# A change to a kernel

A Trainium2 kernel in raw Bass. Each change is traced through the code before it is run; then its result is given, and at the end why.

## The inputs

From the reference program:

~~~python
D_MODEL = 1024
BATCH = 1
SEQ = 512
DEPTH = 1
CHUNK = 64
N_HEADS = D_MODEL // 128
HEAD_DIM = 64
ATT_W = N_HEADS * HEAD_DIM
Q_BLOCK = 128
CONV_C = D_MODEL // 2
CONV_K = 31
PEER_HEADS = 8
PEER_DK = 128
PEER_DHALF = PEER_DK // 2
N_KEYS = 128
N_EXPERTS = N_KEYS * N_KEYS
PEER_TOPK = 16
PEER_BLOCK = 128
ALPHA = (2.0 * DEPTH) ** 0.25
BETA = (8.0 * DEPTH) ** -0.25
LN_EPS = 1e-5
SPLIT_SIZES = (ATT_W, ATT_W, ATT_W, N_HEADS, CONV_C, CONV_C, D_MODEL, D_MODEL)
IN_WIDTH = int(sum(SPLIT_SIZES))
kernel_name = "hybrid_fox_conformer_peer_block"
_drawn_inputs = setup_inputs
def setup_inputs(seed: int = 0) -> dict:
    key = jax.random.key(seed)
    ks = jax.random.split(key, 24)
    f32 = jnp.float32
    nrm = lambda k, shp: jax.random.normal(k, shp, f32)
    L, D = DEPTH, D_MODEL
    return {
        "x": nrm(ks[0], (BATCH, SEQ, D)),
        "c": nrm(ks[1], (BATCH, D)),
        "w_mod": nrm(ks[2], (L, D, 6 * D)) * (0.5 * D ** -0.5),
        "b_mod": nrm(ks[3], (L, 6 * D)) * 0.02,
        "w_in": nrm(ks[4], (L, D, IN_WIDTH)) * D ** -0.5,
        "b_f": jax.random.uniform(ks[5], (L, N_HEADS), f32, 1.0, 5.0),
        "conv_w": nrm(ks[6], (L, CONV_K, CONV_C)) * CONV_K ** -0.5,
        "conv_b": nrm(ks[7], (L, CONV_C)) * 0.02,
        "conv_ln_g": 1.0 + 0.02 * nrm(ks[8], (L, CONV_C)),
        "conv_ln_b": 0.02 * nrm(ks[9], (L, CONV_C)),
        "w_attn_out": nrm(ks[10], (L, ATT_W, D)) * (ATT_W ** -0.5 * BETA),
        "w_conv_out": nrm(ks[11], (L, CONV_C, D)) * (CONV_C ** -0.5 * BETA),
        "w_out": nrm(ks[12], (L, D, D)) * (D ** -0.5 * BETA),
        "ln1_g": 1.0 + 0.02 * nrm(ks[13], (L, D)),
        "ln1_b": 0.02 * nrm(ks[14], (L, D)),
        "peer_wq": nrm(ks[15], (L, D, PEER_HEADS * PEER_DK)) * D ** -0.5,
        "peer_sub_keys": nrm(ks[16], (L, 2, N_KEYS, PEER_DHALF)) * PEER_DHALF ** -0.5,
        "peer_u": nrm(ks[17], (L, N_EXPERTS, D)) * D ** -0.5,
        "peer_v": nrm(ks[18], (L, N_EXPERTS, D)) * BETA,
        "ln2_g": 1.0 + 0.02 * nrm(ks[19], (L, D)),
        "ln2_b": 0.02 * nrm(ks[20], (L, D)),
    }
def setup_inputs(seed=0):
    import zlib
    import numpy as np
    out = dict(_drawn_inputs(seed))
    spreads = {}
    factors = {'conv_b': 3.061, 'conv_ln_g': 3.967, 'conv_ln_b': 4.261, 'ln2_g': 2.835, 'ln2_b': 2.949}
    for name, (base, spread) in spreads.items():
        noise = np.random.default_rng([zlib.crc32(name.encode()), seed]).standard_normal(out[name].shape)
        drawn = base * np.exp(spread * noise) if base else spread * noise
        out[name] = __import__('jax').numpy.asarray(drawn.astype(out[name].dtype))
    for name, factor in factors.items():
        out[name] = (out[name] * factor).astype(out[name].dtype)
    return out
~~~

## The kernel

This version passes the check below. Parts that the changes do not touch are left out, as marked.

~~~python
from contextlib import ExitStack
import concourse.bass as bass
from concourse import mybir
F32 = mybir.dt.float32
F32R = mybir.dt.float32r
I32 = mybir.dt.int32
U32 = mybir.dt.uint32
ALU = mybir.AluOpType
ACT = mybir.ActivationFunctionType
AX = mybir.AxisListType.X
P = 128
D = 1024
T = 512
KD = D // P
TT = T // P
HEADS = 8
DH = 64
AW = HEADS * DH
AT = AW // P
CC = 512
CT = CC // P
TAPS = 31
PH = 8
NK = 128
TOPK = 16
MODT = 6 * D // P
EPS = 1e-5
ALPHA = 2.0 ** 0.25
NEG = -3.0e38
HALF = D // 2
C0, V0, F0, Q0, K0, G0 = 0, 8, 12, 13, 17, 21
# ... lines 32 to 41 stand in the diff
    elif _n >= Y0:
        STREAM.append(("mod", _n - Y0 + 24))
AT_STREAM = {e: s for s, e in enumerate(STREAM)}
TAPS_AHEAD = 5
RECTS = [[(0, 1, 0, 4), (1, 1, 0, 2), (2, 2, 0, 1)],
# ... lines 47 to 50 left out
LISTED = [pair for part in PAIRS for pair in part]
# ... lines 52 to 55 left out
assert all(LISTED.index((i, j)) < n for n, (a, b) in enumerate(LISTED)
# ... lines 57 to 73 left out
QUAD = 32
# ... lines 75 to 94 left out
ZEROS = 16
W_GROUP = BESIDE - 2
V_GROUP = W_GROUP + 1
ROW_GROUP = NG - 4
# ... lines 99 to 105 stand in the diff
        def sb(name, shape, dt, kb):
            return nc.alloc_sbuf_tensor_at(name, shape, dt, offset=base + int(kb * KB))
        def sem(name):
            return ctx.enter_context(nc.semaphore(name))
        bank = [ctx.enter_context(nc.psum_tensor(f"bank{i}", [P, 512], F32)) for i in range(8)]
        act_hi = sb("act_hi", [P, KD, T], F32R, 0)
        act_lo = sb("act_lo", [P, KD, T], F32R, 16)
        raw = sb("raw", [P, RAW, D], F32, 32)
        whi = sb("whi", [P, SPL, D], F32R, 48)
        wlo = sb("wlo", [P, SPL, D], F32R, 60)
        whi0 = sb("whi0", [P, D], F32R, 141)
        wlo0 = sb("wlo0", [P, D], F32R, 145)
        xres = sb("xres", [P, TT, D], F32, 72)
        prob = sb("prob", [P, 1280], F32, 72)
        probT = sb("probT", [P, TT, T], F32, 77)
        qa = sb("qa", [DH + 2, HEADS, T], F32, 88)
        ka = sb("ka", [DH + 2, HEADS, T], F32, 104)
        att_hi = sb("att_hi", [P, AT, T], F32R, 88)
        att_lo = sb("att_lo", [P, AT, T], F32R, 96)
        cvn_hi = sb("cvn_hi", [P, CT, T], F32R, 104)
        cvn_lo = sb("cvn_lo", [P, CT, T], F32R, 112)
        vals = sb("vals", [P, TT, AW], F32, 120)
        sg = sb("sg", [P, 2, T], F32, 128)
        rows1 = sb("rows1", [P, 3, D], F32, 120)
        hc = sb("hc", [P, CT, T + TAPS - 1], F32, 132)
        conv = sb("conv", [P, CT, T], F32, 141)
        ga = sb("ga", [P, KD, T], F32, 149)
        gb = sb("gb", [P, KD, T], F32, 165)
        xn = sb("xn", [P, TT, D], F32, 149)
        uraw = sb("uraw", [P, KD, T], F32, 165)
# ... lines 136 to 141 stand in the diff
        x2s = sb("x2s", [P, D], F32, 100)
        sc2 = sb("sc2", [P, 2 * PH, NK], F32, 112)
        stage = sb("stage", [P, 2, NK, TB], F32, 120)
        eq = sb("eq", [P, 2, TOPK * NCAND], F32, 192)
# ... lines 146 to 149 left out
        zeros = sb("zeros", [P, HALF], F32, 132)
        ring = sb("ring", [P, RING, D], F32, 152)
        acc = sb("acc", [P, TT, D], F32, 184)
        gring = sb("gring", [P, 2, NTB, 4, TB], F32, 72)
        wf = sb("wf", [P, 2, TN], F32, 84)
        vhi = sb("vhi", [P, VR, HALF], F32R, 104)
        vlo = sb("vlo", [P, VR, HALF], F32R, 112)
# ... lines 157 to 179 left out
        ident = small("ident", [P, P], F32)
        iota = small("iota", [P, NK], F32)
        consts = small("consts", [P, P], F32)
        modc = small("modc", [P, MODT], F32)
        bmod = small("bmod", [P, MODT], F32)
# ... lines 185 to 198 left out
        mask = sb("mask", [P, T], F32, 85.5)
# ... lines 200 to 210 left out
        cand, ecand = cand_all[:, 0:PH], cand_all[:, PH:2 * PH]
        cand2 = sb("cand2", [P, PH, NCAND], F32, 188)
        gates_flat = nc.dram_tensor("gates_by_key", [NTB * P * NK * TB, 1], F32, kind="Internal").ap()
        gates_dram = gates_flat.rearrange("(p q b f) o -> p q b (f o)", p=P, q=NK // 4, b=NTB)
# ... lines 215 to 222 stand in the diff
        blk_mm = sem("blk_mm")
        dch = sem("dch")
        ach = sem("ach")
        pch = sem("pch")
        const_r = sem("const_r")
        mask_r = sem("mask_r")
        cs_r = sem("cs_r")
        var_r = sem("var_r")
        dev_r = sem("dev_r")
        xn_r = sem("xn_r")
        xT_mm = sem("xT_mm")
        mod_r = sem("mod_r")
        u_raw = sem("u_raw")
        a_hi = sem("a_hi")
        a_lo = sem("a_lo")
# ... lines 238 to 255 left out
        xa_r = sem("xa_r")
# ... lines 257 to 307 left out
        u_in = [sem(f"u_in{i}") for i in range(RAW)]
# ... lines 309 to 329 left out
            def link(self, ins):
                self.n += 1
                ins.then_inc(self.s, 1)
                self.eng.wait_ge(self.s, self.n)
# ... lines 334 to 352 left out
        def w_parts(n):
            return (whi0, wlo0) if n == 0 else (whi[:, n % SPL, :], wlo[:, n % SPL, :])
# ... lines 355 to 375 left out
        v_half = v_tab.rearrange("(c e) (h d) -> c h e d", e=P, h=2)
        def on_pool(c):
            return any(c - c0 - 2 in steps for c0, steps in zip(S_AT, SEARCHING))
        def low_before(c):
            theirs = sum(on_pool(i) for i in range(c))
            return c - theirs, theirs
# ... lines 382 to 401 stand in the diff
            def load_u(c):
                vector, pool_own = low_before(c - RAW + 1)
                need(sp, u_lo, vector)
                need(sp, u_lo_pool, pool_own)
                if c < RAW:
                    sp.wait_ge(raw_free, len(STREAM) - (len(STREAM) - 1 - c) % RAW)
                sp.dma_start(raw[:, c % RAW, :], u_t[c]).then_inc(u_in[c % RAW], 16)
            def load_v(g, k, half):
                n, c = half * GR + k, chunk(GR * g + k)
                row, landed, _, before = v_row(2 * GR * g + n)
                if before is None:
                    sp.wait_ge(dot_r, SLOTS)
                    sp.wait_ge(w_mul, GR * BESIDE)
                else:
                    need(sp, v_lo, before + 1)
                src = v_half[c, half]
                sp.dma_start(row, src).then_inc(landed, 16)
            def store_gel(m):
                sp.wait_ge(gel_r, 4 * m + 4)
                sp.dma_start(gel_dram[m], gelz[:, m % 2 * 4:m % 2 * 4 + 4, :]).then_inc(gel_out[m % 2], 16)
            def zero(z):
                per = NK // 4 // ZEROS
                sp.dma_start(gates_dram[:, z * per:(z + 1) * per, 0:P // TB, :].rearrange("p q b f -> p q (b f)"),
                             zeros[:].unsqueeze(1).broadcast_to([P, per, HALF])).then_inc(zero_out, 16)
            for c in range(PRE):
                load_u(c)
                if c == 1:
                    sp.wait_ge(zero_r, 1)
# ... lines 430 to 438 left out
            def load_back(pr):
                m = chunk(2 * pr) // 4
                sp.wait_ge(u_mm, CH)
                sp.wait_ge(w_mul, 2 * pr - 4)
                sp.wait_ge(gel_out[m % 2], 16 * (m // 2 + 1))
# ... lines 444 to 446 left out
            for i in range(2):
                sp.wait_ge(stage_out[i], 16 * (LAID * NBT // 16))
            sp.wait_ge(gate_add, 16 * SLOTS)
# ... lines 450 to 474 left out
            for g in range(NG):
                if g == ROW_GROUP:
                    sp.wait_ge(x1_out, 16)
                    sp.dma_start(xfin[:, 0:TD, :], x1_dram[1:TT].rearrange("t p d -> p t d")).then_inc(x1_in, 16)
                    sp.dma_start(xfin[:, TD, :], x1_dram[0]).then_inc(x1_in, 16)
                    for i in range(2):
                        sp.dma_start(rows2[:, 1 + i, :], rows[2 + i:3 + i].broadcast_to([P, D])).then_inc(fin_in, 16)
# ... lines 482 to 486 left out
            for i, t in enumerate((TD, 0, 1)):
                sp.wait_ge(y_p, i + 1)
                r = (t + 1) % TT * P
                sp.dma_start(out[r:r + P, :], xfin[:, t, :]).then_inc(y_out, 16)
            for half in range(2):
                sp.wait_ge(y_r, half + 1)
                cut = slice(half * HALF, (half + 1) * HALF)
                sp.dma_start(out[TD * P:TT * P, cut], xfin[:, TD - 1, cut]).then_inc(y_out, 16)
            sp.wait_ge(y_out, 16 * (TT + 1))
        @block.gpsimd
        def _(pool):
            ch = Chain(pool, pch)
            ch.link(nc.gpsimd.memset(ident[:], 0.0))
            ch.link(nc.gpsimd.affine_select(out=ident[:], in_=ident[:], compare_op=ALU.not_equal, fill=1.0,
                                            base=0, pattern=[[-1, P]], channel_multiplier=1))
# ... lines 502 to 512 stand in the diff
                                    base=T - P, pattern=[[-1, T]], channel_multiplier=1).then_inc(mask_r, 1)
            pool.wait_ge(f_ready, 1)
            for h in range(HEADS):
                pool.dma_start(qa[DH:DH + 1, h, :], frow[h:h + 1, 1, :]).then_inc(aug_in, 16)
                pool.dma_start(ka[DH + 1:DH + 2, h, :], frow[h:h + 1, 0, :]).then_inc(aug_in, 16)
            pool.wait_ge(o_mm, HEADS)
            for t in range(TT):
                pool.dma_start(xres[:, t, :], x[t * P:(t + 1) * P, :]).then_inc(x_again, 16)
            for i in range(2):
                pool.dma_start(rows1[:, 1 + i, :], rows[i:i + 1].broadcast_to([P, D])).then_inc(row_in, 16)
            pool.wait_ge(blk_mm, O0)
            nc.gpsimd.memset(keys[:], 0.0).then_inc(const_r, 1)
            pool.wait_ge(conv_mm, 2)
            nc.gpsimd.memset(zeros[:], 0.0).then_inc(zero_r, 1)
            def gain_bias(dst, src, rows_of, t):
                ch.link(nc.gpsimd.tensor_tensor(src[:, t, :], src[:, t, :], rows_of[:, 1, :], ALU.mult))
                return nc.gpsimd.tensor_tensor(dst[:, t, :], src[:, t, :], rows_of[:, 2, :], ALU.add)
            pool.wait_ge(row_in, 32)
            for i, t in enumerate((3, 2)):
                pool.wait_ge(xa_r, 3 + i)
                gain_bias(xres, outg, rows1, t).then_inc(x1_p, 1)
            pool.wait_ge(x1_p, 2)
            pool.wait_ge(x1_r, 2)
            pool.dma_start(x1_dram.rearrange("t p d -> p t d"), xres[:]).then_inc(x1_out, 16)
            def gather(j):
# ... lines 538 to 544 left out
                pool.indirect_dma_start(
                    out=ring[:, j % RING, :], out_offset=None, in_=u_tab,
                    in_offset=bass.IndirectOffsetOnAxis(ap=idxN[:, j:j + 1], axis=0)).then_inc(ug_in[j % RING], 16)
# ... lines 548 to 551 left out
            def scatter(n):
# ... lines 553 to 557 left out
                pool.indirect_dma_start(
                    out=gates_flat, out_offset=bass.IndirectOffsetOnAxis(ap=selS[:, n:n + 1], axis=0),
                    in_=selW[:, n:n + 1], in_offset=None, compute_op=ALU.add).then_inc(gate_add, 16)
# ... lines 561 to 574 left out
            for n in range(P):
# ... lines 576 to 580 left out
                pool.indirect_dma_start(
                    out=ring[:, n % RING, :], out_offset=None, in_=v_tab,
                    in_offset=bass.IndirectOffsetOnAxis(ap=idxT[:, tok:tok + 1], axis=0)).then_inc(vg_in[n % RING], 16)
            pool.wait_ge(fin_in, 32)
            for i, t in enumerate((TD, 0, 1)):
                pool.wait_ge(xa_r, 6 + i + 1)
                nc.gpsimd.tensor_tensor(xfin[:, t, :], acc[:, t, :], rows2[:, 2, :], ALU.add).then_inc(y_p, 1)
        @block.scalar
        def _(act):
            ch = Chain(act, ach)
            def hi(n):
                s = AT_STREAM[("w", n)]
                act.wait_ge(raw_in[s % RAW], 16 * (s // RAW + 1))
                need(act, blk_mm, n - SPL + 1 if n > SPL else 0)
                nc.scalar.activation(w_parts(n)[0][:, :], raw[:, s % RAW, :], ACT.Copy).then_inc(blk_hi, 1)
            def root(done, ts=slice(0, TT)):
                act.wait_ge(var_r, done)
                nc.scalar.activation(sq[:, 1, ts], sq[:, 0, ts], ACT.Sqrt).then_inc(dev_r, 1)
            def modulated(sh, sc, first, biased):
# ... lines 600 to 606 stand in the diff
                    nc.scalar.activation(act_hi[:, kd, :], uraw[:, kd, :], ACT.Copy).then_inc(a_hi, 1)
# ... lines 608 to 624 stand in the diff
                if n >= Q0:
                    act.wait_ge(blk_mm, n + 1)
                    dst = qa if n < K0 else ka
                    for r in range(2):
                        ins = nc.scalar.activation(dst[0:DH, 2 * ((n - Q0) % 4) + r, :],
                                                   bank[z_bank[n]][r * DH:(r + 1) * DH, :], ACT.Copy,
                                                   scale=-DH ** -0.5 if n < K0 else 1.0)
                    ins.then_inc(z_act, 1)
                if n == Q0:
                    act.wait_ge(f_log, 1)
                    ch.link(nc.scalar.activation(frow[:, 3, :], frow[:, 2, :], ACT.Abs))
                    ch.link(nc.scalar.activation(frow[:, 3, :], frow[:, 3, :], ACT.Exp, scale=-1.0))
                    nc.scalar.activation(frow[:, 3, :], frow[:, 3, :], ACT.Ln, bias=1.0).then_inc(f_exp, 1)
                elif n == F0 - 1:
                    act.wait_ge(blk_mm, F0)
                    for t in range(2):
                        nc.scalar.activation(vals[:, t, :], bank[4 + t][:, :], ACT.Copy).then_inc(v_act, 1)
                elif n < V0 and (n - C0) % 2 == 1:
                    i = (n - C0) // 2
                    act.wait_ge(blk_mm, n + 1)
                    need(act, hc_r, i - 1)
                    nc.scalar.activation(sg[:, i % 2, :], bank[z_bank[n]][:, :], ACT.Sigmoid).then_inc(z_act, 1)
            def exp_tile(h, q):
                act.wait_ge(nmax, 4 * h + q + 1)
                w = P * (q + 1)
                nc.scalar.activation(prob[:, tri(q):tri(q) + w], bank[4 + q % 2][:, 0:w], ACT.Exp,
                                     scale=-1.0, bias=att_s[:, 1, q:q + 1], accum_out=att_s[:, 2, q:q + 1]).then_inc(p_exp, 1)
# ... lines 652 to 660 left out
            def gate_tile(n):
                act.wait_ge(blk_mm, n + 1)
# ... lines 663 to 689 left out
            for i in range(CT):
                act.wait_ge(conv_c, i + 1)
                nc.scalar.activation(hc[:, i, 0:T], conv[:, i, :], ACT.Square).then_inc(conv_q, 1)
# ... lines 693 to 704 left out
            for j in range(4):
                hi(Y0 + 6 + j)
                for m in (2 * j, 2 * j + 1):
                    act.wait_ge(m_raw, m + 1)
                    nc.scalar.activation(act_hi[:, m, :], ga[:, m, :], ACT.Copy).then_inc(a_hi, 1)
# ... lines 710 to 713 left out
            for t in (3, 2):
                scaled(outg, xres, t).then_inc(xa_r, 1)
            for half in range(2):
                root(3 + half, slice(2 * half, 2 * half + 2))
                act.wait_ge(scale_r, 3 + half)
                scaled(xn, xres, 2 * half + 1).then_inc(xa_r, 1)
            modulated(24, 32, KD, KD)
            act.wait_ge(x1_out, 16)
            for n in range(W0, NBLK):
                if n + 2 < NBLK:
                    hi(n + 2)
                act.wait_ge(blk_mm, n + 1)
# ... lines 726 to 731 left out
            def part_u(c):
                act.wait_ge(u_in[c % RAW], 16 * (c // RAW + 1))
                need(act, u_mm, c - SPL + 1)
                nc.scalar.activation(whi[:, c % SPL, :], raw[:, c % RAW, :], ACT.Copy).then_inc(u_hi, 1)
# ... lines 736 to 830 left out
            for i, t in enumerate((TD, 0, 1, 2)):
                if i:
                    root(5 + i, slice(t, t + 1))
                if i < 3:
                    act.wait_ge(scale_r, 5 + i)
                    nc.scalar.activation(acc[:, t, :], acc[:, t, :], ACT.Copy,
                                         scale=sq[:, 2, t:t + 1]).then_inc(xa_r, 1)
        @block.vector
        def _(dve):
            ch = Chain(dve, dch)
            link = ch.link
            done = [0]
            def until(n):
                while done[0] <= AT_STREAM[("w", n)]:
                    entry()
            def entry():
                s = done[0]
                kind, n = STREAM[s]
                dve.wait_ge(raw_in[s % RAW], 16 * (s // RAW + 1))
                if kind == "mod":
                    nc.vector.scalar_tensor_tensor(out=raw[:, s % RAW, :], in0=raw[:, s % RAW, :], scalar=1.0,
                                                   in1=cs[:], op0=ALU.mult, op1=ALU.mult,
                                                   accum_out=modc[:, n:n + 1]).then_inc(raw_free, 1)
                else:
                    dve.wait_ge(blk_hi, n + 1)
                    high, low = w_parts(n)
                    nc.vector.tensor_tensor(low[:, :], raw[:, s % RAW, :], high[:, :].bitcast(F32),
                                            ALU.subtract).then_inc(raw_free, 1)
                done[0] += 1
            def bn(src, t, i):
                return nc.vector.bn_stats(stats[:, t, i, :], src[:, t, i * HALF:(i + 1) * HALF])
            def scales(last, roots, between=lambda: None, shift=True, ts=slice(0, TT), meanwhile=None):
                link(last)
                between()
                for t in range(ts.start, ts.stop):
                    last = nc.vector.bn_aggr(mv[:, t, :], stats[:, t, :, :].rearrange("p a b -> p (a b)"))
                link(last)
                nc.vector.tensor_scalar(sq[:, 0, ts], mv[:, ts, 1], EPS, None, ALU.add).then_inc(var_r, 1)
                if meanwhile is not None:
                    link(meanwhile())
                between()
                dve.wait_ge(dev_r, roots)
                link(nc.vector.reciprocal(sq[:, 2, ts], sq[:, 1, ts]))
                link(nc.vector.tensor_tensor(sq[:, 3, ts], sq[:, 2, ts], sq[:, 2, ts], ALU.mult))
                link(nc.vector.tensor_tensor(sq[:, 3, ts], sq[:, 3, ts], sq[:, 0, ts], ALU.mult))
                link(nc.vector.tensor_scalar(sq[:, 3, ts], sq[:, 3, ts], -0.5, 1.5, ALU.mult, ALU.add))
                link(nc.vector.tensor_tensor(sq[:, 2, ts], sq[:, 2, ts], sq[:, 3, ts], ALU.mult))
                if shift:
                    nc.vector.scalar_tensor_tensor(out=sq[:, 3, ts], in0=mv[:, ts, 0], scalar=-1.0, in1=sq[:, 2, ts],
                                                   op0=ALU.mult, op1=ALU.mult).then_inc(scale_r, 1)
# ... lines 881 to 886 left out
            def finished(dst, src, rows_of, t, cut=slice(0, D)):
                return nc.vector.scalar_tensor_tensor(out=dst[:, t, cut], in0=src[:, t, cut],
                                                      scalar=sq[:, 2, t:t + 1], in1=rows_of[:, 2, cut],
                                                      op0=ALU.mult, op1=ALU.add)
            def low_part(kd, before):
                dve.wait_ge(a_hi, before + kd + 1)
                nc.vector.tensor_tensor(act_lo[:, kd, :], uraw[:, kd, :], act_hi[:, kd, :].bitcast(F32),
                                        ALU.subtract).then_inc(a_lo, 1)
            def bias(m, n, one):
# ... lines 896 to 922 stand in the diff
                k, i = taps[j]
                if k == 0:
                    nc.vector.tensor_scalar(conv[:, i, :], hc[:, i, 0:T], convw[:, i, 0:1], convv[:, 0, i:i + 1],
                                            ALU.mult, ALU.add).then_inc(conv_d, 1)
                else:
                    dve.wait_ge(conv_d, j - DC + 1)
                    nc.vector.scalar_tensor_tensor(out=conv[:, i, :], in0=hc[:, i, k:k + T],
                                                   scalar=convw[:, i, k:k + 1], in1=conv[:, i, :],
                                                   op0=ALU.mult, op1=ALU.add).then_inc(conv_d, 1)
            until(3)
            for n in range(G0):
                if n > 1:
                    until(n + 2)
                if n == F0:
                    dve.wait_ge(blk_mm, n + 1)
                    nc.vector.tensor_scalar(frow[:, 2, :], bank[z_bank[n]][0:HEADS, :], bf[:, 0:1], None,
                                            ALU.add).then_inc(f_log, 1)
                    dve.wait_ge(f_log, 1)
                    nc.vector.memset(frow[:, 1, :], 1.0).then_inc(z_dve, 1)
                elif n == Q0 + 1:
# ... lines 943 to 945 left out
                    link(nc.vector.tensor_tensor_scan(frow[:, 0, :], frow[:, 1, :], frow[:, 2, :], 0.0,
                                                      ALU.mult, ALU.add))
                    nc.vector.tensor_scalar(frow[:, 1, :], frow[:, 0, :], -1.0, None, ALU.mult).then_inc(f_ready, 1)
                elif n == F0 - 1:
                    dve.wait_ge(blk_mm, F0)
                    for t in range(2, 4):
# ... lines 952 to 958 stand in the diff
                    dve.wait_ge(hc_r, i + 1)
                    nc.vector.nop().then_inc(z_dve, 1)
                if n >= V0:
                    dve.wait_ge(hc_r, CT)
                    for j in range(TAPS_AHEAD * (n - V0), TAPS_AHEAD * (n - V0 + 1)):
                        tap(j)
            def score_max(h, q):
                dve.wait_ge(s_mm, 4 * h + q + 1)
                w = P * (q + 1)
                nc.vector.tensor_tensor_reduce(out=bank[4 + q % 2][:, 0:w], in0=bank[4 + q % 2][:, 0:w],
                                               in1=mask[:, T - w:T], scale=1.0, scalar=-NEG, op0=ALU.add,
                                               op1=ALU.min, accum_out=att_s[:, 1, q:q + 1]).then_inc(nmax, 1)
# ... lines 971 to 1007 left out
            def merge(j, g, n):
                dve.wait_ge(blk_mm, n + 1)
# ... lines 1010 to 1020 left out
            nc.vector.tensor_scalar(rbc[:, 0, :], bank[5][:, :], EPS, None, ALU.add).then_inc(conv_v, 1)
# ... lines 1022 to 1039 left out
            for j in range(4):
# ... lines 1041 to 1043 left out
                for r in range(2):
                    nc.vector.tensor_tensor(ga[:, 2 * j + r, :], ga[:, 2 * j + r, :], gb[:, 2 * j + r, :],
                                            ALU.add).then_inc(m_raw, 1)
                for r in range(2):
                    m = 2 * j + r
                    dve.wait_ge(a_hi, KD + m + 1)
                    nc.vector.tensor_tensor(act_lo[:, m, :], ga[:, m, :], act_hi[:, m, :].bitcast(F32),
                                            ALU.subtract).then_inc(a_lo, 1)
# ... lines 1052 to 1062 left out
            def gate_bank(t, half):
# ... lines 1064 to 1066 left out
                else:
                    dve.wait_ge(blk_mm, O0 + 4 * half + 4)
# ... lines 1069 to 1096 left out
            nc.vector.nop().then_inc(mod_r, 1)
            scales(gated(1), 2, meanwhile=lambda: centred(outg, xres, rows1, 0))
            finished(xres, outg, rows1, 0).then_inc(x1_r, 1)
            link(centred(outg, xres, rows1, 1))
            finished(xres, outg, rows1, 1).then_inc(x1_r, 1)
# ... lines 1102 to 1106 left out
            scaled(xn, xres, 0).then_inc(xn_r, 1)
# ... lines 1108 to 1112 left out
            scaled(xn, xres, 2).then_inc(xn_r, 1)
# ... lines 1114 to 1118 left out
            dve.wait_ge(raw_free, done[0])
# ... lines 1120 to 1126 left out
            def dot(j):
                dve.wait_ge(ug_in[j % RING], 16 * (j // RING + 1))
                nc.vector.scalar_tensor_tensor(out=ring[:, j % RING, :], in0=ring[:, j % RING, :], scalar=1.0,
                                               in1=x2s[:], op0=ALU.mult, op1=ALU.mult,
                                               accum_out=own_a[:, j:j + 1]).then_inc(dot_r, 1)
# ... lines 1132 to 1154 left out
            both = [(h, s) for h in range(PH) for s in range(2)]
            heads = range(PH)
            def select(s):
# ... lines 1158 to 1175 left out
                if s == 0:
                    first = si[:, :, 0, :].bitcast(I32)
# ... lines 1178 to 1313 left out
            def add(g, half, first):
                for t in range(TD):
# ... lines 1316 to 1321 left out
                    else:
                        nc.vector.tensor_tensor(dst, dst, src, ALU.add).then_inc(pv_add, 1)
# ... lines 1324 to 1353 left out
            def group(g, first=False, last=False):
                for k in range(GR):
# ... lines 1356 to 1374 left out
                    if last and k == 4:
                        dve.wait_ge(quad_mm, QUAD)
# ... lines 1377 to 1445 left out
            for t in range(TD):
                gated(NG - 1, t, 1)
                scales(last_sum(t, 1), 6 + t, shift=t < TD - 1, ts=slice(t, t + 1),
                       meanwhile=lambda: centred(acc, xfin, rows2, t))
            for half in range(2):
                finished(xfin, acc, rows2, TD - 1, slice(half * HALF, (half + 1) * HALF)).then_inc(y_r, 1)
        @block.tensor
        def _(pe):
            mm = nc.tensor.matmul
            def three(o, wh, wl, mh, ml, start, stop):
# ... lines 1456 to 1476 stand in the diff
                low_ready(n)
                for kd in range(KD):
                    w = slice(kd * P, (kd + 1) * P)
                    last = three(o, whi[:, n % SPL, w], wlo[:, n % SPL, w], act_hi[:, kd, :], act_lo[:, kd, :],
                                 kd == 0, kd == KD - 1)
                last.then_inc(blk_mm, 1)
            def side_by_side(n, count, before, banks_read):
                low_ready(n)
                pe.wait_ge(u_raw, banks_read)
                for kd in range(KD):
                    pe.wait_ge(a_lo, before + kd + 1)
                    for i in range(count):
                        if kd == 0 and i:
                            low_ready(n + i)
                        w = slice(kd * P, (kd + 1) * P)
                        high, low = w_parts(n + i)
                        last = three(bank[i][:, :], high[:, w], low[:, w], act_hi[:, kd, :], act_lo[:, kd, :],
                                     kd == 0, kd == KD - 1)
                        if kd == KD - 1:
                            last.then_inc(blk_mm, 1)
            def rows_block(n, b, o0, blocks=1, tile_done=None):
                for i in range(blocks):
                    low_ready(n + i)
                for t in range(TT):
                    for kk in range(2 * blocks):
                        kd = 2 * b + kk
                        s = (n + kk // 2) % SPL
                        w = slice(kk % 2 * HALF, (kk % 2 + 1) * HALF)
                        c = slice(t * P, (t + 1) * P)
                        last = three(bank[o0 + t][:, :], act_hi[:, kd, c], act_lo[:, kd, c],
                                     whi[:, s, w], wlo[:, s, w], kd == 0, kd == KD - 1)
# ... lines 1508 to 1517 stand in the diff
                    z_wait(pe, n)
                    tile(n, bank[z_bank[n]][:, :])
            def scores(h, q):
                pe.wait_ge(z_act, by_act.index(K0 + h // 2) + 1)
                need(pe, p_exp, 4 * h + q - 1)
                w = P * (q + 1)
                mm(bank[4 + q % 2][:, 0:w], qa[:, h, q * P:(q + 1) * P], ka[:, h, 0:w],
                   start=True, stop=True).then_inc(s_mm, 1)
            def prob_T(h, q):
                pe.wait_ge(p_norm, 4 * h + q + 1)
                need(pe, pT_sb, 4 * h + q - 1)
                for k in range(q + 1):
                    last = nc.tensor.transpose(bank[6 + q % 2][:, k * P:(k + 1) * P],
                                               prob[:, tri(q) + k * P:tri(q) + (k + 1) * P], ident[:])
# ... lines 1532 to 1559 left out
            def branch_block(n, j, src_hi, src_lo, first):
                low_ready(n)
                for r in range(2):
                    for k in range(AT):
                        pe.wait_ge(part_lo, first + k + 1)
# ... lines 1565 to 1567 left out
                last.then_inc(blk_mm, 1)
            pe.wait_ge(z_act, len(by_act))
            branch_block(Y0, 0, att_hi, att_lo, 0)
            pe.wait_ge(conv_d, CT * TAPS)
# ... lines 1572 to 1586 left out
            def gate_row(dg, banks, n):
                pe.wait_ge(g_dg, n)
                for half in range(2):
                    last = mm(bank[banks + half][:, :], consts[:],
# ... lines 1591 to 1593 left out
            for half in range(2):
                for b in range(4):
                    if half == 0:
                        pe.wait_ge(a_lo, KD + 2 * b + 2)
                    if half == 0 or b < 2:
                        rows_block(O0 + 4 * half + b, b, 4 * half, 1, o1_mm if b == 3 else None)
                    elif b == 2:
                        rows_block(O0 + 4 * half + b, b, 4 * half, 2, o1_mm)
                    if half == 0 and b == 0:
                        pe.wait_ge(y_free, 8)
# ... lines 1604 to 1610 stand in the diff
                last = nc.tensor.transpose(bank[2 + kd // 4][:, kd % 4 * P:(kd % 4 + 1) * P], uraw[:, kd, 0:P], ident[:])
            last.then_inc(xs_mm, 1)
            for h in range(2, PH):
                pe.wait_ge(z_act, len(by_act) + h - 1)
                tile(W0 + h, bank[h % 2][:, :])
# ... lines 1616 to 1705 left out
            def beside(g, half, k):
                r = g - V_GROUP
                four = 0 <= r < 2
                first = 4 * r if r < 2 else 8 + 3 * (r - 2)
# ... lines 1710 to 1713 left out
            def group(g, last=False):
# ... lines 1715 to 1724 left out
                if not last:
                    for k in range(GR):
                        second_product(g, k, 1)
                        if g == W_GROUP and k == 3:
                            pe.wait_ge(own_w, 1)
                            pe.wait_ge(gel_r, CH)
                            nc.tensor.transpose(bank[0][:, 0:P], own_a[:], ident[:]).then_inc(wT_mm, 1)
# ... lines 1732 to 1744 left out
def kernel(**inputs):
# ... lines 1746 to 1750 left out
    def tiles(w):
        return w.reshape(KD, P, -1, P).transpose(2, 1, 0, 3).reshape(-1, P, D)
    def branch(w):
        return w.reshape(AT, P, 4, 2, P).transpose(2, 1, 3, 0, 4).reshape(4, P, D)
    w_in = a["w_in"][0]
    o = [0, AW, 2 * AW, 3 * AW, 3 * AW + HEADS]
    ca, cbc = o[4], o[4] + CC
    gates = cbc + CC
    wv = w_in[:, o[2]:o[3]].reshape(4, 2, P, AW).transpose(0, 2, 1, 3).reshape(4, P, D)
    pairs = np.stack([tiles(w_in[:, ca:cbc]), tiles(w_in[:, cbc:gates])], 1).reshape(2 * CT, P, D)
    branches = np.concatenate([branch(a["w_attn_out"][0]), branch(a["w_conv_out"][0])])
    w_out = a["w_out"][0].reshape(4, 2, P, 2, HALF).transpose(3, 0, 2, 1, 4).reshape(8, P, D)
    wblk = np.concatenate([
        pairs, wv, tiles(w_in[:, o[3]:o[3] + P]), tiles(w_in[:, o[0]:o[1]]), tiles(w_in[:, o[1]:o[2]]),
        tiles(w_in[:, gates:]), branches, w_out, tiles(a["peer_wq"][0])])
# ... lines 1766 to 1771 stand in the diff
        "b_fc": a["b_f"][0][:, None],
        "conv_wc": a["conv_w"][0].reshape(TAPS, CT, P).transpose(2, 1, 0),
        "conv_vec": np.stack([a["conv_b"][0], a["conv_ln_g"][0], a["conv_ln_b"][0]]).reshape(3, CT, P).transpose(2, 0, 1),
        "keys_t": a["peer_sub_keys"][0].transpose(0, 2, 1),
        "u_t": a["peer_u"][0].reshape(CH, P, KD, P).transpose(0, 3, 2, 1).reshape(CH, P, D),
        "u_tab": a["peer_u"][0],
        "v_tab": a["peer_v"][0],
        "rows": np.stack([a["ln1_g"][0], a["ln1_b"][0], a["ln2_g"][0], a["ln2_b"][0]]),
# ... lines 1780 to 1790 left out
~~~

## The check

Each version is built for the chip and then run in the instruction-level simulator with its race detector on. The run must end, and the outputs must be finite and agree with the reference within bounds. A version can fail by a data race, a semaphore race, a deadlock, NaN or inf, wrong values, a read of memory that it has not written, or a refusal by the build. The simulator fills memory that was never written with NaN and refuses most reads of bytes that still belong to an earlier tile. The race detector takes semaphore waits and drains, with what follows from them, as order. Queue order serves between TensorE's matmuls and transposes, except in the row-tile case below; on another engine it does not order a compute instruction's write after an earlier compute instruction's read, whatever the distance. It also counts as data races, when nothing orders them, two engines on one PSUM bank and 32-partition quadrant, reads included; two matmuls from different row tiles of one tiling mode into one bank and quadrant; and two Pool instructions in which different Q7 cores both read or both write the same 16 partitions, the cores being counted from each operand's start partition. A wait on an engine's compute instruction covers its earlier compute instructions. Most reads of SBUF or PSUM bytes last written under another tensor's name are refused, padding included.

## Change 1, to the kernel above

~~~diff
--- before.py
+++ after.py
@@ -32,10 +32,11 @@
 Y0, O0, W0, NBLK = 37, 45, 53, 61
 RAW = 4
 SPL = 3
-STREAM = [("mod", 0), ("mod", 8), ("mod", 1), ("mod", 9), ("w", 0), ("mod", 2), ("w", 1), ("mod", 10), ("w", 2)]
-for _m in range(3, 8):
-    STREAM += [("mod", _m), ("mod", _m + 8)]
-for _n in range(3, NBLK):
+FIRST = 3
+DOTTED = (0, 3, 6, 7)
+BY_ROWS = ((1, 2), (4, 5))
+STREAM = []
+for _n in range(NBLK):
     STREAM.append(("w", _n))
     if G0 <= _n < Y0 and (_n - G0) % 2 == 0:
         STREAM.append(("mod", (_n - G0) // 2 + 16))
@@ -99,7 +100,7 @@
 assert len(DOT_F) == FILL and len(DOT_G) == GR
 assert sum(DOT_F) + sum(DOT_G) * V_GROUP == SLOTS
 assert [sum(n) for n in LOWS] == [STEPS[0], STEPS[2]]
-def build(nc, x, cb, b_modc, w_modt, wblk, b_fc, conv_wc, conv_vec, keys_t, u_t, u_tab, v_tab, rows, out):
+def build(nc, x, cb, ccol, w_modn, b_modc, w_modt, wblk, b_fc, conv_wc, conv_vec, keys_t, u_t, u_tab, v_tab, rows, out):
     with ExitStack() as ctx:
         KB = 1024
         base = (nc.sbuf_base + 31) // 32 * 32
@@ -136,6 +137,12 @@
         attT = sb("attT", [P, AT, T], F32, 181)
         frow = sb("frow", [HEADS, 4, T], F32, 189)
         cs = sb("cs", [P, D], F32, 197)
+        modn = [sb(f"modn{i}", [P, KD, HALF], F32, 88 + 16 * i) for i in range(len(BY_ROWS))]
+        early_w = [sb(f"early_w{i}", [P, 2, D], F32, at) for i, at in enumerate((181, 189, 120, 128))]
+        cwide = sb("cwide", [P, KD, QUAD], F32, 136)
+        cside = sb("cside", [P, KD], F32, 137)
+        strips = sb("strips", [P, 1], F32, 137.5)
+        mrows = sb("mrows", [P, HALF], F32, 179)
         rbc = sb("rbc", [P, 4, T], F32, 189)
         qT = sb("qT", [P, PH, T], F32, 72)
         gelz = sb("gelz", [P, PS, TN], F32, 88)
@@ -215,8 +222,13 @@
         gel_dram = nc.dram_tensor("gelu_ahead", [SPILL // 4, P, 4, TN], F32, kind="Internal").ap()
         x1_dram = nc.dram_tensor("x_after_first", [TT, P, D], F32, kind="Internal").ap()
         small_in = sem("small_in")
-        x_in = [sem(f"x_in{t}") for t in range(TT)]
+        first_in = [sem(f"first_in{t}") for t in range(TT)]
         c_in = sem("c_in")
+        wide_r = sem("wide_r")
+        modn_in = [sem(f"modn_in{i}") for i in range(len(BY_ROWS))]
+        rows_mm = sem("rows_mm")
+        rows_sb = sem("rows_sb")
+        turned = sem("turned")
         raw_in = [sem(f"raw_in{i}") for i in range(RAW)]
         raw_free = sem("raw_free")
         blk_hi = sem("blk_hi")
@@ -382,20 +394,33 @@
         block = ctx.enter_context(nc.Block())
         @block.sync
         def _(sp):
+            sp.dma_start(cside[:], ccol).then_inc(c_in, 16)
             sp.dma_start(cs[:], cb.broadcast_to([P, D])).then_inc(c_in, 16)
-            for s in range(RAW):
-                sp.dma_start(raw[:, s, :], w_modt[STREAM[s][1]]).then_inc(raw_in[s], 16)
-                sp.dma_start(xres[:, s, :], x[s * P:(s + 1) * P, :]).then_inc(x_in[s], 16)
+            for t in range(TT):
+                sp.dma_start(xres[:, t, :], x[t * P:(t + 1) * P, :]).then_inc(first_in[t], 16)
+            def load_early(i):
+                sp.dma_start(early_w[i][:], w_modt[DOTTED[i]:DOTTED[i] + KD + 1:KD].rearrange("m p d -> p m d")
+                             ).then_inc(first_in[i], 16)
+            def load_natural(i):
+                sp.dma_start(modn[i][:], w_modn[i]).then_inc(modn_in[i], 16)
+            load_early(0)
             for dst, src in ((bmod[:], b_modc), (bf[:], b_fc), (convw[:], conv_wc), (convv[:], conv_vec)):
                 sp.dma_start(dst, src).then_inc(small_in, 16)
+            for n in range(FIRST):
+                sp.dma_start(raw[:, n, :], wblk[n]).then_inc(raw_in[n], 16)
+            load_natural(0)
+            load_early(1)
+            load_natural(1)
+            load_early(2)
+            load_early(3)
             def stream(s):
                 kind, n = STREAM[s]
                 if s >= RAW:
                     sp.wait_ge(raw_free, s - RAW + 1)
                 sp.dma_start(raw[:, s % RAW, :], w_modt[n] if kind == "mod" else wblk[n]).then_inc(raw_in[s % RAW], 16)
-            for s in range(RAW, len(STREAM)):
+            for s in range(FIRST, len(STREAM)):
                 stream(s)
-            sp.wait_ge(const_r, 2)
+            sp.wait_ge(const_r, 5)
             for side in range(2):
                 sp.dma_start(keys[side * DH:(side + 1) * DH, side * NK:(side + 1) * NK],
                              keys_t[side]).then_inc(small_in, 16)
@@ -502,11 +527,13 @@
             nc.gpsimd.iota(iota[:], pattern=[[1, NK]], base=0, channel_multiplier=0,
                            allow_small_or_imprecise_dtypes=True)
             nc.gpsimd.iota(tokI[:], pattern=[[0, 2]], base=0, channel_multiplier=1)
-            nc.gpsimd.memset(consts[:], 1.0 / CC)
-            ch.link(nc.gpsimd.memset(hc[:, :, 0:TAPS - 1], 0.0))
-            ch.link(nc.gpsimd.memset(qa[DH:DH + 2, :, :], 1.0))
+            nc.gpsimd.memset(consts[:], 1.0 / CC).then_inc(const_r, 1)
+            pool.wait_ge(rows_mm, len(BY_ROWS))
+            pool.wait_ge(mod_r, KD)
+            nc.gpsimd.memset(hc[:, :, 0:TAPS - 1], 0.0).then_inc(const_r, 1)
+            nc.gpsimd.memset(qa[DH:DH + 2, :, :], 1.0).then_inc(const_r, 1)
             nc.gpsimd.memset(ka[DH:DH + 2, :, :], 1.0).then_inc(const_r, 1)
-            pool.wait_ge(const_r, 1)
+            pool.wait_ge(const_r, 4)
             pool.wait_ge(xa_r, 2)
             ch.link(nc.gpsimd.memset(mask[:], 0.0))
             nc.gpsimd.affine_select(out=mask[:], in_=mask[:], compare_op=ALU.is_ge, fill=-NEG,
@@ -600,7 +627,8 @@
                 for kd in range(KD):
                     act.wait_ge(mod_r, biased + (kd if first == 0 else 0) + 1)
                     act.wait_ge(xT_mm, first + kd + 1)
-                    nc.scalar.activation(uraw[:, kd, :], bank[kd][:, :], ACT.Identity,
+                    xT = bank[FIRST + kd % 4] if first == 0 else bank[kd]
+                    nc.scalar.activation(uraw[:, kd, :], xT[:, :], ACT.Identity,
                                          scale=modc[:, sc + kd:sc + kd + 1],
                                          bias=modc[:, sh + kd:sh + kd + 1]).then_inc(u_raw, 1)
                     act.wait_ge(u_raw, first + kd + 1)
@@ -608,17 +636,17 @@
             def scaled(dst, src, t):
                 return nc.scalar.activation(dst[:, t, :], src[:, t, :], ACT.Identity, scale=sq[:, 2, t:t + 1],
                                             bias=sq[:, 3, t:t + 1])
-            act.wait_ge(c_in, 16)
+            act.wait_ge(c_in, 32)
+            nc.scalar.activation(cside[:], cside[:], ACT.Silu).then_inc(cs_r, 1)
             nc.scalar.activation(cs[:], cs[:], ACT.Silu).then_inc(cs_r, 1)
-            hi(0)
             root(1)
             act.wait_ge(scale_r, 1)
             for t in (2, 3):
                 scaled(xn, xres, t).then_inc(xa_r, 1)
-            hi(1)
-            hi(2)
+            for n in range(FIRST):
+                hi(n)
             modulated(0, 8, 0, 0)
-            hi(3)
+            hi(FIRST)
             for n in range(G0):
                 if n > 1:
                     hi(n + 2)
@@ -896,27 +924,61 @@
                 link(nc.vector.tensor_tensor(modc[:, m:m + n], modc[:, m:m + n], bmod[:, m:m + n], ALU.add))
                 if one:
                     link(nc.vector.tensor_scalar(modc[:, m:m + n], modc[:, m:m + n], 1.0, None, ALU.add))
+            def early(i, j):
+                m = DOTTED[i] + KD * j
+                dve.wait_ge(first_in[i], 32)
+                return nc.vector.scalar_tensor_tensor(out=early_w[i][:, j, :], in0=early_w[i][:, j, :], scalar=1.0,
+                                                      in1=cs[:], op0=ALU.mult, op1=ALU.mult,
+                                                      accum_out=modc[:, m:m + 1])
+            def with_bias(kd, last):
+                link(last)
+                both = modc[:, kd:kd + KD + 1:KD]
+                nc.vector.tensor_tensor(both, both, bmod[:, kd:kd + KD + 1:KD], ALU.add).then_inc(mod_r, 1)
+            def rows_out(i):
+                dve.wait_ge(rows_mm, i + 1)
+                nc.vector.tensor_copy(mrows[:], bank[7][:, :]).then_inc(rows_sb, 1)
+            def turned_in(i):
+                kd = BY_ROWS[i][0]
+                dve.wait_ge(turned, i + 1)
+                four = [v.rearrange("p (s k) -> p s k", s=2) for v in (modc[:, 0:2 * KD], bmod[:, 0:2 * KD], bank[7][:, 0:4])]
+                nc.vector.tensor_tensor(four[0][:, :, kd:kd + 2], four[2], four[1][:, :, kd:kd + 2],
+                                        ALU.add).then_inc(mod_r, 2)
             dve.wait_ge(cs_r, 1)
+            nc.vector.tensor_copy(cwide[:], cside[:].unsqueeze(2).broadcast_to([P, KD, QUAD])).then_inc(wide_r, 1)
+            dve.wait_ge(const_r, 1)
+            nc.vector.tensor_reduce(out=strips[:], in_=ident[:, 0:P:QUAD], axis=AX, op=ALU.add).then_inc(wide_r, 1)
             for t in range(TT):
-                entry()
-                dve.wait_ge(x_in[t], 16)
+                dve.wait_ge(first_in[t], 16)
                 bn(xres, t, 0)
                 last = bn(xres, t, 1)
-            scales(last, 1, entry)
+            dve.wait_ge(cs_r, 2)
+            scales(last, 1)
             scaled(xn, xres, 0)
             scaled(xn, xres, 1).then_inc(xn_r, 1)
             dve.wait_ge(small_in, 64)
             link(nc.vector.tensor_scalar(bmod[:, 8:16], bmod[:, 8:16], 1.0, None, ALU.add))
-            until(2)
-            for kd in range(KD + 1):
-                if kd < KD:
-                    while done[0] <= AT_STREAM[("mod", 8 + kd)]:
-                        entry()
-                    dve.wait_ge(raw_free, done[0])
-                    both = modc[:, kd:kd + 9:8]
-                    nc.vector.tensor_tensor(both, both, bmod[:, kd:kd + 9:8], ALU.add).then_inc(mod_r, 1)
-                if kd:
-                    low_part(kd - 1, 0)
+            early(0, 0)
+            with_bias(0, early(0, 1))
+            until(0)
+            low_part(0, 0)
+            until(FIRST - 1)
+            rows_out(0)
+            turned_in(0)
+            early(1, 0)
+            low_part(1, 0)
+            with_bias(3, early(1, 1))
+            low_part(2, 0)
+            low_part(3, 0)
+            rows_out(1)
+            turned_in(1)
+            early(2, 0)
+            low_part(4, 0)
+            with_bias(6, early(2, 1))
+            low_part(5, 0)
+            early(3, 0)
+            low_part(6, 0)
+            with_bias(7, early(3, 1))
+            low_part(7, 0)
             DC = CT
             taps = [(k, i) for k in range(TAPS) for i in range(DC)]
             def tap(j):
@@ -952,7 +1014,7 @@
                         nc.vector.tensor_copy(vals[:, t, :], bank[4 + t][:, :]).then_inc(v_dve, 1)
                 elif n < V0 and (n - C0) % 2 == 1:
                     i = (n - C0) // 2
-                    dve.wait_ge(const_r, 1)
+                    dve.wait_ge(const_r, 2)
                     dve.wait_ge(z_act, by_act.index(n) + 1)
                     nc.vector.tensor_tensor(hc[:, i, TAPS - 1:], bank[z_bank[n - 1]][:, :], sg[:, i % 2, :],
                                             ALU.mult).then_inc(hc_r, 1)
@@ -1456,21 +1518,20 @@
                 mm(o, wh, mh, start=start, stop=False)
                 mm(o, wh, ml, start=False, stop=False)
                 return mm(o, wl, mh, start=False, stop=stop)
-            def transposes(again):
+            def turn(kd, ts, into):
+                for t in ts:
+                    last = nc.tensor.transpose(into[:, t * P:(t + 1) * P], xn[:, t, kd * P:(kd + 1) * P], ident[:])
+                if ts[-1] == TT - 1:
+                    last.then_inc(xT_mm, 1)
+            def transposes():
                 for ts in ((0, 1), (2, 3)):
                     for t in ts:
-                        if not again:
-                            pe.wait_ge(*((xn_r, 1) if t < 2 else (xa_r, t - 1)))
-                        elif t % 2 == 0:
+                        if t % 2 == 0:
                             pe.wait_ge(xn_r, t // 2 + 2)
                         else:
                             pe.wait_ge(xa_r, t // 2 + 5)
                     for kd in range(KD):
-                        for t in ts:
-                            last = nc.tensor.transpose(bank[kd][:, t * P:(t + 1) * P], xn[:, t, kd * P:(kd + 1) * P],
-                                                       ident[:])
-                        if ts[-1] == TT - 1:
-                            last.then_inc(xT_mm, 1)
+                        turn(kd, ts, bank[kd])
             def low_ready(n):
                 pe.wait_ge(raw_free, AT_STREAM[("w", n)] + 1)
             def tile(n, o):
@@ -1508,10 +1569,57 @@
                     if t < TT - 1 and tile_done is not None:
                         last.then_inc(tile_done, 1)
                 last.then_inc(blk_mm, blocks)
+            def first_products(kd):
+                pe.wait_ge(a_lo, kd + 1)
+                for n in range(FIRST):
+                    if kd == 0:
+                        low_ready(n)
+                    w = slice(kd * P, (kd + 1) * P)
+                    high, low = w_parts(n)
+                    last = three(bank[n][:, :], high[:, w], low[:, w], act_hi[:, kd, :], act_lo[:, kd, :],
+                                 kd == 0, kd == KD - 1)
+                    if kd == KD - 1:
+                        last.then_inc(blk_mm, 1)
+            def late_turn(kd):
+                pe.wait_ge(u_raw, kd - 3)
+                turn(kd, range(TT), bank[FIRST + kd % 4])
+            def mod_rows(i):
+                if i:
+                    pe.wait_ge(mod_r, BY_ROWS[i - 1][1] + 1)
+                pe.wait_ge(modn_in[i], 16)
+                for pair in range(0, KD, 4):
+                    for j in range(4):
+                        last = mm(bank[7][j * QUAD:(j + 1) * QUAD, :], cwide[:, pair + j, :], modn[i][:, pair + j, :],
+                                  start=pair == 0, stop=pair == KD - 4)
+                last.then_inc(rows_mm, 1)
+            def mod_columns(i):
+                pe.wait_ge(rows_sb, i + 1)
+                for j in range(4):
+                    last = mm(bank[7][:, j:j + 1], mrows[:, j * P:(j + 1) * P], strips[:], start=True, stop=True)
+                last.then_inc(turned, 1)
             pe.wait_ge(const_r, 1)
-            transposes(False)
-            side_by_side(0, 3, 0, 3)
-            for n in range(3, G0):
+            pe.wait_ge(wide_r, 2)
+            pe.wait_ge(xn_r, 1)
+            for kd in range(4):
+                turn(kd, (0, 1), bank[FIRST + kd])
+            pe.wait_ge(xa_r, 2)
+            for kd in range(4):
+                turn(kd, (2, 3), bank[FIRST + kd])
+            first_products(0)
+            mod_rows(0)
+            late_turn(4)
+            mod_columns(0)
+            first_products(1)
+            late_turn(5)
+            first_products(2)
+            late_turn(6)
+            mod_rows(1)
+            first_products(3)
+            mod_columns(1)
+            late_turn(7)
+            for kd in range(4, KD):
+                first_products(kd)
+            for n in range(FIRST, G0):
                 if V0 <= n < F0:
                     rows_block(n, n - V0, 4)
                 else:
@@ -1604,7 +1712,7 @@
                         gate_row(dg1, 6, 1)
                 if half == 0:
                     pe.wait_ge(g_row, 1)
-            transposes(True)
+            transposes()
             side_by_side(W0, 2, 2 * KD, KD + 2)
             pe.wait_ge(u_raw, 2 * KD)
             for kd in range(KD):
@@ -1766,6 +1874,9 @@
     arrays = {
         "x": a["x"][0],
         "cb": a["c"],
+        "ccol": a["c"].reshape(KD, P).T,
+        "w_modn": a["w_mod"][0].reshape(KD, P, 6, KD, P)[:, :, 0:2].transpose(3, 1, 0, 2, 4)[[k for p in BY_ROWS for k in p]].reshape(
+            len(BY_ROWS), 2, P, KD, 2, P).transpose(0, 2, 3, 4, 1, 5).reshape(len(BY_ROWS), P, KD, HALF),
         "b_modc": a["b_mod"][0].reshape(MODT, P).T,
         "w_modt": a["w_mod"][0].T.reshape(MODT, P, D),
         "wblk": wblk,
~~~

### Trace

1. The diff in order.
 - `STREAM` loses the 16 early "mod" entries. `FIRST`, `DOTTED` and `BY_ROWS` are new.
 - `build` takes `ccol` and `w_modn`.
 - New SBUF: `modn` (88, 104 KiB), `early_w` (181, 189, 120, 128), `cwide` 136, `cside` 137, `strips` 137.5, `mrows` 179.
 - `x_in` becomes `first_in`. New semaphores are `wide_r`, `modn_in`, `rows_mm`, `rows_sb` and `turned`.
 - The SP prologue is reordered, and its `const_r` wait goes from 2 to 5.
 - Pool increments `const_r` four times before `keys`.
 - ACT `modulated` reads banks 3 to 6 on its first pass and applies Silu to `cside`.
 - DVE gains `early`, `with_bias`, `rows_out` and `turned_in`. Its `hc` wait becomes `const_r` 2.
 - PE gains `turn`, `first_products`, `late_turn`, `mod_rows` and `mod_columns`, and uses bank 7.
 - The host adds two arrays.

2. Stream: do slots and counts still match? Entries 0, 1, 2 are weights 0, 1, 2 in raw slots 0 to 2, loaded with `raw_in[n]` +16. `stream(3)` has s < RAW and does not wait; `stream(4)` waits `raw_free` 1. Sixteen entries left, a multiple of RAW, so the `load_u` slot formula keeps its residue. `hi(3)` writes `whi[:, 0]`, which weight 0 never used because `w_parts(0)` is `whi0`. This holds.

3. Host layout. `w_modn` ends as [i, p, k, s·256 + r·128 + q]. Quadrant j of bank 7 sums k = j and k = j + 4. `strips` sums `ident[:, 0:P:QUAD]`, which is 1 on partitions 0, 32, 64 and 96 only, so `mod_columns` adds one row of each quadrant. Column j = 2s + r lands in `modc[:, s*8 + kd + r]` through `four[0][:, :, kd:kd + 2]`. The values are right, and the +1 on `bmod[:, 8:16]` is linked beforehand.

4. PSUM legality. `mod_rows` writes at partitions 0, 32, 64 and 96 with 32 stationary columns and K = 128: different column tiles, one row tile. `start=pair == 0` opens each quadrant once, and the Trainium skill's PSUM page makes clearing per bank and quadrant, so the four groups do not disturb each other. `turned_in` has one PSUM input and one SBUF input, which that page allows.

5. Bank 7 hand-offs. `rows_out(0)` waits `rows_mm` 1; `mod_columns(0)` waits `rows_sb` 1; `turned_in(0)` waits `turned` 1. `mod_rows(1)` waits `mod_r` 3, reached by `with_bias(0)` (1) plus `turned_in(0)` (+2), so DVE has finished reading. `rows_out(1)` overwrites `mrows` after `rows_mm` 2, which covers the PE reads of `mod_columns(0)`.

6. Banks 3 to 6. `late_turn(4)` overwrites bank 3 after `u_raw` 1, `late_turn(7)` bank 6 after `u_raw` 4. ACT's read ends before its increment, so these are ordered. ACT sees `xT_mm` kd + 1 only from the turn that includes t = 3.

7. Deadlock by hand.
 - kd 0: DVE `with_bias(0)` gives `mod_r` 1; ACT raises `a_hi` 1; DVE `low_part(0)` follows, then weights 1 and 2; PE `first_products(0)` and `mod_rows(0)`.
 - Middle: `turned_in(0)` gives 3, and ACT continues to kd 2. `with_bias(3)` gives 4. DVE does `low_part(3)`, needing `xT_mm` 4, given long before. PE passes `first_products(2)` and `mod_rows(1)`, so `rows_out(1)` proceeds.
 - Last: `mod_columns(1)` then `late_turn(7)`; `with_bias(7)` gives `mod_r` 8 and `low_part(7)` gives `a_lo` 8.
 No cycle appears.

8. Aliases. Does `mrows` (179 to 181) survive `uraw[:, 7]`, the same bytes? ACT writes that after `xT_mm` 8, incremented by `late_turn(7)`, which PE issues after `mod_columns(1)`; the wait covers the earlier read. `qa` and `ka` lie on `modn`; Pool waits `rows_mm` 2. `hc` lies on `early_w[3]`, `cwide` and `strips`; Pool also waits `mod_r` 8, behind the link on `early(3, 1)` and behind `turned_in(1)`. `vals` and `sg` are written after block products that need `a_lo` 8.

9. `const_r`: consts 1, hc 2, qa 3, ka 4, keys 5. One engine makes all five, and the DVE `hc` wait of 2 covers consts and hc. SP's 5 needs `keys`. `c_in` has two DMAs but ACT waits for 32, their total, so neither can stand in for the other there.

10. `first_in` differs. SP issues `sp.dma_start(xres[:, t, :], x[t * P:(t + 1) * P, :]).then_inc(first_in[t], 16)` for t = 0 to 3, then `load_early(0)`, whose DMA does `.then_inc(first_in[i], 16)`. `load_early(1)`, `(2)` and `(3)` follow. Does anything hold those back until DVE has passed `dve.wait_ge(first_in[t], 16)`? Between them SP only starts more DMAs; its first wait is in `stream(4)`, after all four.

11. So on `first_in[0]` two DMAs, each worth 16, may be in flight while DVE waits for 16. The count can come from x tile 0, from `early_w[0]`, or a mixture. The Trainium skill's DMA page says completion is not FIFO per issuing engine, and warns that two DMAs in flight sharing one semaphore let a wait pass before the first has landed. It asks for one semaphore per in-flight slot. `early`'s wait for 32 is the full total and is sound; the wait for 16 is not.

12. What follows at that wait: `bn(xres, t, 0)` reads `xres[:, t]`, with no other wait on that load. The same holds for t = 1, 2 and 3. The removed `x_in[t]` carried one DMA each, so the ambiguity is new. By contrast `raw_in` slots receive a second DMA only after `raw_free`, and `modn_in` has one semaphore per load.

13. Weighing. Arithmetic, bank hand-offs, aliases and progress all closed. What stays open is `first_in[t]` at 16: a wait that either of two unordered DMA increments can meet, with the `xres` read behind it possibly unordered as a consequence. It is met at the first `bn`, on every build. Actual values would likely come out right if the x load lands first, so wrong values rank below. The forecast is a semaphore race; the doubt is whether the detector takes one SP queue's DMA increments as ordered.

Verdict before the run: it fails with a semaphore race (chance of passing: 24 in 100).

### Result

The version failed with a semaphore race.

~~~text
SemaphoreRace: DVE (I-5539) waits for semaphore $101 first_in0 >= 16, which can be met by SP (I-158) (incremented it to 16) and also by SP (I-162) (incremented it to 32): on hardware the wait may pass after either.
~~~

## Trying a fix

Steps 10 and 11 found it: on $101 `first_in0`, I-158 (to 16) is the `xres` tile 0 load and I-162 (to 32) is `load_early(0)`. All four indices need the order. Separately, the `hc` and `qa` memsets lost their Pool link.

~~~diff
--- before.py
+++ after.py
@@ -400,4 +400,5 @@
                 sp.dma_start(xres[:, t, :], x[t * P:(t + 1) * P, :]).then_inc(first_in[t], 16)
             def load_early(i):
+                sp.wait_ge(first_in[i], 16)
                 sp.dma_start(early_w[i][:], w_modt[DOTTED[i]:DOTTED[i] + KD + 1:KD].rearrange("m p d -> p m d")
                              ).then_inc(first_in[i], 16)
@@ -532,4 +533,5 @@
             pool.wait_ge(mod_r, KD)
             nc.gpsimd.memset(hc[:, :, 0:TAPS - 1], 0.0).then_inc(const_r, 1)
+            pool.wait_ge(const_r, 2)
             nc.gpsimd.memset(qa[DH:DH + 2, :, :], 1.0).then_inc(const_r, 1)
             nc.gpsimd.memset(ka[DH:DH + 2, :, :], 1.0).then_inc(const_r, 1)
~~~

SP now issues each second `first_in` DMA after the first has landed, so 16 means `xres`; no semaphore is added and no cycle arises. Pool's wait for `const_r` 2 orders `hc`, whose core 4 writes partitions 64 to 79, before `qa` and `ka`, whose start at 64 makes that core 0. Without it a Pool race would likely follow. Left-out lines remain the main doubt. Chance of passing: 83 in 100.

The patched version passed the check.

The run confirms that the patched version passes; it was not run on a chip. The new SP wait cures the semaphore fault but adds more order than needed: `load_early(i)` and every SP load behind it are held until the `xres` tile has landed, so that overlap is given up. The `const_r` hunk was not tested alone, so this run does not show whether the check would fail without it; by the rule on Q7 cores stated under the check, the two memsets need the order.

## Why change 1 failed

The rule is that a wait proves a load only if no other increment can fill its count. The Trainium skill's DMA page gives the reason: completion is not FIFO per issuing engine. Before the change `x_in[t]` had one DMA each.

The result on a chip could be wrong: `bn(xres, t, 0)` may read rows that have not landed, giving wrong statistics (not run).

The trace in hindsight. The forecast was right, by the real cause: steps 10 and 11 decided it. Step 9 is weak: it closed `const_r` with "One engine makes all five", though the memsets of `hc` and `qa`, which different Q7 cores write on partitions 64 and 65, had lost the link between them. The patched version adds a wait there; whether the check would have objected without it is not run. The doubt in step 13, whether DMA increments from one SP queue count as ordered, is settled: they do not.

To carry over. When a change lets a second DMA raise an existing semaphore, list every wait on it: with both in flight, a wait below their sum proves neither transfer landed, even when both are issued from one queue.
